# A change to a kernel

A Trainium2 kernel in Tile. Each change is traced through the code before it is run; then its result is given, and at the end why.

## The inputs

From the reference program:

~~~python
D_MODEL = 1024
BATCH = 1
SEQ = 1024
DEPTH = 1
D_A = 1024
N_HEADS = 4
HEAD_DIM = D_A // N_HEADS
QK_CONV = 4
CHUNK = 64
D_B = 1024
DW_K = 31
EPS = 1e-6
SPLIT_SIZES = (D_A, D_A, D_A, D_A, N_HEADS, N_HEADS, D_A,
               2 * D_B, D_B,
               D_MODEL, D_MODEL)
N_PROJ = int(sum(SPLIT_SIZES))
SPLIT_POINTS = tuple(int(s) for s in np.cumsum(SPLIT_SIZES)[:-1])
kernel_name = "hybrid_mlstm_conformer_conv_gated_merge"
_first_inputs = setup_inputs
_narrow_inputs = setup_inputs
_drawn_inputs = setup_inputs
def setup_inputs(seed: int = 0) -> dict:
    key = jax.random.key(seed)
    ks = jax.random.split(key, 16)
    L = DEPTH
    nrm = lambda k, shape, scale: jax.random.normal(k, shape, jnp.float32) * scale
    f_bias = jnp.tile(jnp.linspace(3.0, 6.0, N_HEADS, dtype=jnp.float32), (L, 1))
    b_if = jnp.concatenate([nrm(ks[3], (L, N_HEADS), 0.1),
                            f_bias + nrm(ks[4], (L, N_HEADS), 0.1)], axis=-1)
    return {
        "x": nrm(ks[0], (BATCH, SEQ, D_MODEL), 1.0),
        "norm_g": 1.0 + nrm(ks[1], (L, D_MODEL), 0.02),
        "w_in": nrm(ks[2], (L, D_MODEL, N_PROJ), D_MODEL ** -0.5),
        "b_if": b_if,
        "conv_qk_w": nrm(ks[5], (L, QK_CONV, 2 * D_A), QK_CONV ** -0.5),
        "conv_qk_b": nrm(ks[6], (L, 2 * D_A), 0.02),
        "mhn_g": 1.0 + nrm(ks[7], (L, D_A), 0.02),
        "dw_w": nrm(ks[8], (L, DW_K, D_B), DW_K ** -0.5),
        "dw_b": nrm(ks[9], (L, D_B), 0.02),
        "ln_g": 1.0 + nrm(ks[10], (L, D_B), 0.02),
        "ln_b": nrm(ks[11], (L, D_B), 0.02),
        "w_pa": nrm(ks[12], (L, D_A, D_MODEL), D_A ** -0.5),
        "w_pb": nrm(ks[13], (L, D_B, D_MODEL), D_B ** -0.5),
        "w_out": nrm(ks[14], (L, D_MODEL, D_MODEL), D_MODEL ** -0.5),
        "final_g": 1.0 + nrm(ks[15], (D_MODEL,), 0.02),
    }
def setup_inputs(seed=0):
    import zlib
    import numpy as np
    out = dict(_first_inputs(seed))
    spreads = {}
    factors = {'norm_g': 5.851,
     'conv_qk_b': 200.0,
     'mhn_g': 140.405,
     'dw_b': 7.698,
     'ln_g': 133.176,
     'ln_b': 126.552,
     'final_g': 23.367}
    for name, (base, spread) in spreads.items():
        noise = np.random.default_rng([zlib.crc32(name.encode()), seed]).standard_normal(out[name].shape)
        drawn = base * np.exp(spread * noise) if base else spread * noise
        out[name] = __import__('jax').numpy.asarray(drawn.astype(out[name].dtype))
    for name, factor in factors.items():
        out[name] = (out[name] * factor).astype(out[name].dtype)
    return out
def setup_inputs(seed=0):
    out = dict(_narrow_inputs(seed))
    wider = {'mhn_g': 4.65, 'ln_g': 4.65, 'ln_b': 4.67, 'final_g': 3.21}
    for name, times in wider.items():
        mean = out[name].mean()
        out[name] = (mean + times * (out[name] - mean)).astype(out[name].dtype)
    return out
def setup_inputs(seed=0):
    import zlib
    import numpy as np
    out = dict(_drawn_inputs(seed))
    spreads = {}
    factors = {}
    for name, (base, spread) in spreads.items():
        noise = np.random.default_rng([zlib.crc32(name.encode()), seed]).standard_normal(out[name].shape)
        drawn = base * np.exp(spread * noise) if base else spread * noise
        out[name] = __import__('jax').numpy.asarray(drawn.astype(out[name].dtype))
    for name, factor in factors.items():
        out[name] = (out[name] * factor).astype(out[name].dtype)
    return out
~~~

## The kernel

This version passes the check below.

~~~python
from contextlib import ExitStack, nullcontext
from itertools import chain, islice
import concourse.bass as bass
import concourse.tile as tile
from concourse import mybir
from concourse.masks import make_identity
from concourse._compat import with_exitstack
F32 = mybir.dt.float32
F32R = mybir.dt.float32r
AF = mybir.ActivationFunctionType
ALU = mybir.AluOpType
PSUM = bass.MemoryType.PSUM
DRAM = bass.MemoryType.DRAM
P = 128
S = 1024
D = 1024
KT = D // P
TT = S // P
H = 4
DH = 256
CS = 256
NC = S // CS
KQ = 4
KD = 31
EPS = 1e-6
BIG = 1e30
PASSES = ((0, 0), (0, 1), (1, 0))
LATER = 1200
VW = DH + 2
VN = DH + 2 * H
Q0, K0, V0, O0, IF0, ZA0, GA0_, GB0_, ZB0, MA0, MB0 = (
    0, 1024, 2048, 3072, 4096, 4104, 5128, 6152, 7176, 8200, 9224)
DMA_LOW = "tsb"
ORDER = ("q0 mb0 k0 ma0 gb1 ga1 q1 o0 za0 k1 mb1 gb2 ga2 ma1 q2 o1 za1 k2 gb3 ga3 mb2 q3 o2 za2 k3 ma2 "
         "zb0 zb1 zb2 zb3 o3 za3 mb3 ma3")
LN_AT = 27
@with_exitstack
def kernel_body(ctx: ExitStack, tc: tile.TileContext, x, norm_g, w_in, b_if, conv_qk_w, conv_qk_b,
                      mhn_g, dw_w, dw_b, ln_g, ln_b, w_pa, w_pb, w_out, final_g, out):
    nc = tc.nc
    x, out = x[0], out[0]
    w_in, w_pa, w_pb, w_out = w_in[0], w_pa[0], w_pb[0], w_out[0]
    def pool(name, bufs=1, **kw):
        cm = tc.tile_pool(name=name, bufs=bufs, **kw)
        return cm, cm.__enter__()
    def close(cm):
        cm.__exit__(None, None, None)
    cpool = ctx.enter_context(tc.tile_pool(name="cpool", bufs=1))
    dpool = ctx.enter_context(tc.tile_pool(name="dpool", bufs=1, space=DRAM))
    ms_cm, ms_pool = pool("ms_pool", bufs=4, space=PSUM)
    pj_cm, pj_pool = pool("pj_pool", bufs=2, space=PSUM)
    state = {"pj": pj_pool, "ms": ms_pool, "tail": None}
    def pj(name):
        return state["pj"].tile([P, S], F32, tag="pj", name=name)
    def ms(name, shape=None):
        return state["ms"].tile(shape or [P, 512], F32, tag="ms", name=name)
    dram = lambda name, shape: dpool.tile(shape, F32, name=name)
    c_dram, q_dram, k_dram, g_dram, u_dram, oa_dram, sga_dram, sgb_dram, m1_dram, z_dram = (
        dram(n, [KT, P, S]) for n in ("c_dram", "q_dram", "k_dram", "g_dram", "u_dram", "oa_dram", "sga_dram", "sgb_dram", "m1_dram", "z_dram"))
    v_dram = dram("v_dram", [H, S, DH])
    s1_dram = dram("s1_dram", [P, S])
    r_dram = dram("r_dram", [H, S])
    ac_dram = dram("ac_dram", [H, NC])
    mu_dram = dram("mu_dram", [2, TT, P])
    ident = cpool.tile([P, P], F32, name="ident")
    make_identity(nc, ident)
    ones = cpool.tile([P, 2], F32, name="ones")
    nc.gpsimd.memset(ones, 1.0)
    half = cpool.tile([P, TT], F32, name="half")
    nc.gpsimd.memset(half, -0.5)
    bif = cpool.tile([H, 2], F32, name="bif")
    par = cpool.tile([P, 112], F32, name="par")
    dww = cpool.tile([P, 2 * 124], F32, name="dww")
    cols = cpool.tile([P, TT, 4, H], F32, name="cols")
    acb = cpool.tile([P, H, NC], F32, name="acb")
    cw = lambda k, t: par[:, k * 16 + t:k * 16 + t + 1]
    cb = lambda t: par[:, 64 + t:65 + t]
    mg = lambda t: par[:, 80 + t:81 + t]
    db = lambda t: par[:, 88 + t:89 + t]
    lg = lambda t: par[:, 96 + t:97 + t]
    lb = lambda t: par[:, 104 + t:105 + t]
    dw = lambda k, t: dww[:, k * KT + t:k * KT + t + 1]
    def split(hi, lo, src):
        ins = nc.scalar.copy(hi, src)
        nc.vector.tensor_tensor(lo, src, hi.bitcast(F32), op=ALU.subtract)
        return ins
    def mm3(ps, pairs, first=True, last=True, lo_last=False):
        todo = [(a[p], b[q]) for a, b in pairs for p, q in PASSES]
        if lo_last:
            todo = [(a[p], b[q]) for p, q in PASSES for a, b in pairs]
        for j, (a, b) in enumerate(todo):
            nc.tensor.matmul(ps, a, b, start=(first and j == 0), stop=(last and j == len(todo) - 1))
    hb_cm, hb_pool = pool("hb_pool", side="right", reuse_waits="tile")
    hb = hb_pool.tile([P, 4, 2, 4, 512], F32R, name="hb")
    wq_cm, wq = pool("wq", side="right", reuse_waits="tile")
    def hpair(k, sl):
        hf, a = divmod(sl.start, 512)
        b = a + sl.stop - sl.start
        blk = 2 * hf + k // 4
        return hb[:, blk, 0, k % 4, a:b], hb[:, blk, 1, k % 4, a:b]
    jobs = []
    def load_v(n, l):
        h, r = jobs[n]["h"], jobs[n]["rawv"]
        rows = slice(l * 4 * P, (l + 1) * 4 * P)
        nc.sync.dma_start(r[:, l, :, 0:DH],
                          w_in[rows, V0 + h * DH:V0 + (h + 1) * DH].rearrange("(k p) c -> p k c", p=P))
        if h == 0:
            nc.sync.dma_start(r[:, l, :, DH:VN],
                              w_in[rows, IF0:IF0 + 2 * H].rearrange("(k p) c -> p k c", p=P))
    def load(n):
        if n < len(jobs) and "raw" not in jobs[n]:
            j = jobs[n]
            if n == 0:
                raw = state["st"].tile([P, 8 * VN], F32, name="raw0")
            else:
                raw = wq.tile([P, 4 * 512], F32, tag="raw", name=f"raw{n}", bufs=2)
            j["raw"] = raw
            if j["kind"] == "v":
                j["nv"] = VN if n == 0 else DH
                j["rawv"] = raw.rearrange("p (l k c) -> p l k c", l=2, k=4)
                if n:
                    load_v(n, 0)
                    load_v(n, 1)
            else:
                r = raw.rearrange("p (b k c) -> p b k c", b=4, k=4)
                j["rawb"] = raw.rearrange("p (b n) -> p b n", b=4)
                for b, (t, l) in enumerate(((1, 0), (0, 0), (0, 1), (1, 1))):
                    c0 = j["c"][t]
                    nc.sync.dma_start(r[:, b, :, :], w_in[l * 4 * P:(l + 1) * 4 * P, c0:c0 + P].rearrange(
                        "(k p) c -> p k c", p=P))
    def halves(n, tag):
        return [wq.tile([P, 2 * 512], F32R, tag=x, name=f"{x}{n}{tag}", bufs=4) for x in ("hi", "lo")]
    def prep_v(n, l):
        j = jobs[n]
        load(n)
        two = halves(n, l) if n else [state["st"].tile([P, 4 * VN], F32R, name=f"{x}0_{l}") for x in ("hi", "lo")]
        hi, lo = [t.rearrange("p (k c) -> p k c", k=4) for t in two]
        split(hi, lo, j["rawv"][:, l])
        j[l] = (hi, lo)
    def prep(n):
        if n >= len(jobs):
            return
        j = jobs[n]
        if j["kind"] == "v":
            for l in range(2):
                prep_v(n, l)
                yield
            return
        raw = j["rawb"]
        def pair(tag, src):
            nb = src.shape[1]
            hi, lo = [t[:, 0:nb * 512].rearrange("p (b n) -> p b n", b=nb) for t in halves(n, tag)]
            if tag in DMA_LOW and not j["plain"]:
                nc.scalar.copy(hi, src)
                nc.scalar.activation(lo, hi.bitcast(F32), AF.Copy, scale=-1.0)
                nc.gpsimd.dma_start(lo, src, accum_op=ALU.add)
            else:
                split(hi, lo, src)
            return [tuple(t[:, b].rearrange("p (k c) -> p k c", k=4) for t in (hi, lo)) for b in range(nb)]
        if j["plain"]:
            a21, a11 = pair("a", raw[:, 0:2])
            yield
            a12, a22 = pair("b", raw[:, 2:4])
            j["w"] = ((a11, a12), (a21, a22))
            return
        yield
        a11, a12 = pair("a", raw[:, 1:3])
        sm = [wq.tile([P, 2, 512], F32, tag="sum", name=f"sum{n}_{i}", bufs=2) for i in range(2)]
        nc.vector.tensor_tensor(sm[0][:, 0], raw[:, 0], raw[:, 3], op=ALU.add)
        nc.vector.tensor_tensor(sm[0][:, 1], sm[0][:, 0], raw[:, 1], op=ALU.add)
        yield
        s1, s2 = pair("t", sm[0])
        nc.vector.tensor_tensor(sm[1][:, 0], raw[:, 0], raw[:, 1], op=ALU.add)
        nc.vector.tensor_tensor(sm[1][:, 1], sm[0][:, 1], raw[:, 2], op=ALU.add)
        yield
        s3, s4 = pair("s", sm[1])
        yield
        (a22,) = pair("b", raw[:, 3:4])
        j["w"] = (a11, a12, s1, s2, s3, s4, a22)
    def startup(st_pool):
        gr = st_pool.tile([1, D], F32, name="gr")
        one_row = st_pool.tile([1, P], F32, name="one_row")
        nc.gpsimd.memset(one_row, 1.0)
        xts, evac, scaled = {}, {}, {}
        after = lambda ins: tc.issue_after(ins.ins) if ins is not None else nullcontext()
        def load_x(t):
            if t < TT:
                xts[t] = st_pool.tile([P, D], F32, tag="xt", name=f"xt{t}", bufs=4)
                nc.sync.dma_start(xts[t], x[t * P:(t + 1) * P, :])
        load_x(0)
        nc.sync.dma_start(gr, norm_g[0:1, :])
        load(0)
        load_v(0, 0)
        load_x(1)
        load_v(0, 1)
        load_x(2)
        ng = [ms("ng0"), ms("ng1")]
        for hf in range(2):
            nc.tensor.matmul(ng[hf], one_row, gr[:, hf * 512:(hf + 1) * 512], start=True, stop=True)
        for t in range(TT):
            load_x(t + 3)
            xt = xts.pop(t)
            sq = st_pool.tile([P, D], F32, tag="sq", name=f"sq{t}")
            ss = st_pool.tile([P, 1], F32, tag="ss", name=f"ss{t}", bufs=2)
            with after(evac.get(t - 2)):
                nc.scalar.activation(sq, xt, AF.Square, accum_out=ss)
            rs = st_pool.tile([P, 1], F32, tag="rs", name=f"rs{t}", bufs=2)
            with after(scaled.get(t - 1)):
                nc.vector.tensor_scalar(rs, ss, 1.0 / D, EPS, op0=ALU.mult, op1=ALU.add)
            nc.gpsimd.tensor_tensor(rs, rs, half[:, 0:1], op=ALU.pow)
            hn = st_pool.tile([P, D], F32, tag="hn", name=f"hn{t}", bufs=2)
            for hf in range(2):
                hs = slice(hf * 512, (hf + 1) * 512)
                scaled[t] = nc.vector.scalar_tensor_tensor(hn[:, hs], xt[:, hs], rs, ng[hf], op0=ALU.mult, op1=ALU.mult)
            ps = pj(f"xT{t}")
            for k in range(KT):
                nc.tensor.transpose(ps[:, k * P:(k + 1) * P], hn[:, k * P:(k + 1) * P], ident)
            if t < 2:
                with after(scaled[t]):
                    prep_v(0, t)
            hv = hb[:, 2 * (t // 4):2 * (t // 4) + 2, :, :, (t % 4) * P:(t % 4 + 1) * P]
            psv = ps.rearrange("p (l k c) -> p l k c", l=2, k=4)
            evac[t] = split(hv[:, :, 0], hv[:, :, 1], psv)
            yield
    def load_params(st_pool):
        ra = st_pool.tile([112, P], F32, name="ra")
        nc.sync.dma_start(ra[0:64, :], conv_qk_w[0].rearrange("k (t p) -> (k t) p", p=P))
        for r0, n, src in ((64, 16, conv_qk_b), (80, 8, mhn_g), (88, 8, dw_b), (96, 8, ln_g), (104, 8, ln_b)):
            nc.sync.dma_start(ra[r0:r0 + n, :], src[0].rearrange("(t p) -> t p", p=P))
        nc.sync.dma_start(bif, b_if[0].rearrange("(j h) -> h j", h=H))
        rd = st_pool.tile([124, 2, P], F32, name="rd")
        dsrc = dw_w[0].rearrange("k (t p) -> (k t) p", p=P)
        for j in range(2):
            nc.sync.dma_start(rd[:, j, :], dsrc[j * 124:(j + 1) * 124, :])
        ps = ms("par_ps")
        nc.tensor.transpose(ps[:, 0:112], ra, ident[0:112, 0:112])
        for j in range(2):
            nc.tensor.transpose(ps[:, 112 + j * 124:112 + (j + 1) * 124], rd[:, j, :], ident[0:124, 0:124])
        nc.vector.tensor_copy(par, ps[:, 0:112])
        nc.vector.tensor_copy(dww, ps[:, 112:360])
    ift = cpool.tile([P, TT, 2 * H], F32, name="ift")
    def v_job(n, h):
        j = jobs[n]
        nv = DH if h else VN
        v_rows = v_dram[h].rearrange("(g t p) c -> g p t c", g=2, p=P)
        def wpair(k):
            hi, lo = j[k // 4]
            return hi[:, k % 4, :], lo[:, k % 4, :]
        if h == 0:
            for t in range(TT):
                if t:
                    state["start"](t + 1)
                if t % 4 == 0:
                    vt = state["st"].tile([P, 4, DH], F32, tag="vt", name=f"vt0_{t}", bufs=2)
                ps = ms(f"v0_{t}")
                sl = slice(t * P, (t + 1) * P)
                mm3(ps[:, 0:nv], [(hpair(k, sl), wpair(k)) for k in range(KT)], lo_last=t < 2)
                nc.scalar.copy(vt[:, t % 4, :], ps[:, 0:DH])
                nc.vector.tensor_copy(ift[:, t, :], ps[:, DH:nv])
                if t % 4 == 3:
                    nc.sync.dma_start(v_rows[t // 4], vt)
                yield
            return
        for g in ((1, 0) if h == H - 1 else (0, 1)):
            vt = state["tmp"].tile([P, 4, DH], F32, tag="tmp", name=f"vt{h}_{g}", bufs=5)
            for i in range(4):
                t = g * 4 + i
                if i % 2 == 0:
                    ps = state["qb"].tile([P, 2, DH], F32, tag="qb", name=f"v{h}_{t}")
                mm3(ps[:, i % 2, :], [(hpair(k, slice(t * P, (t + 1) * P)), wpair(k)) for k in range(KT)])
                yield
                if i % 2:
                    nc.scalar.copy(vt[:, i - 1:i + 1, :], ps)
            nc.sync.dma_start(v_rows[g], vt)
    def gates():
        g_cm, gp = pool("gp", reuse_waits="tile")
        row = lambda n: gp.tile([H, S], F32, name=n)
        ir, fr, ab, e, u, w = (row(n) for n in ("ir", "fr", "ab", "er", "ur", "wr"))
        st = gp.tile([P, S], F32, name="gst")
        nc.gpsimd.memset(st, 0.0)
        on = gp.tile([H, NC, CS], F32, name="onr")
        nc.gpsimd.memset(on, 1.0)
        nc.gpsimd.memset(on[:, :, 0:1], 0.0)
        for j, dst in ((0, ir), (1, fr)):
            for hf in range(2):
                ps = ms(f"ifT{j}{hf}")
                for t in range(4):
                    nc.tensor.transpose(ps[0:H, t * P:(t + 1) * P], ift[:, hf * 4 + t, j * H:(j + 1) * H], ident)
                nc.scalar.activation(dst[:, hf * 512:(hf + 1) * 512], ps[0:H, :], AF.Identity, bias=bif[:, j:j + 1])
        nc.scalar.activation(ab, fr, AF.Abs)
        nc.scalar.activation(e, ab, AF.Exp, scale=-1.0)
        nc.vector.tensor_scalar(u, e, 1.0, None, op0=ALU.add)
        nc.scalar.activation(ab, u, AF.Ln)
        nc.vector.tensor_scalar(w, u, -1.0, None, op0=ALU.add)
        nc.vector.tensor_tensor(w, e, w, op=ALU.subtract)
        nc.vector.reciprocal(u, u)
        nc.vector.tensor_tensor(w, w, u, op=ALU.mult)
        nc.vector.tensor_tensor(ab, ab, w, op=ALU.add)
        lf = fr
        nc.vector.scalar_tensor_tensor(lf, fr, 0.0, ab, op0=ALU.min, op1=ALU.subtract)
        m, b = ab, w
        nc.vector.tensor_tensor_scan(m, lf, ir, 0.0, op0=ALU.add, op1=ALU.max)
        nc.vector.tensor_tensor_scan(b, on.rearrange("p c s -> p (c s)"), lf, 0.0, op0=ALU.mult, op1=ALU.add)
        R = e
        nc.vector.tensor_tensor(R, b, m, op=ALU.subtract)
        nc.sync.dma_start(r_dram, R)
        C = u
        nc.vector.tensor_tensor(C, ir, b, op=ALU.subtract)
        nc.vector.tensor_copy(st[0:H, :], C)
        for c in range(NC):
            sl = slice(c * CS, (c + 1) * CS)
            if c:
                nc.scalar.activation(st[32:32 + H, sl], R[:, sl], AF.Exp, bias=m[:, c * CS - 1:c * CS])
            if c < NC - 1:
                nc.scalar.activation(st[64:64 + H, sl], C[:, sl], AF.Exp, bias=R[:, (c + 1) * CS - 1:(c + 1) * CS])
        nc.scalar.activation(st[96:96 + H, :], m, AF.Exp, scale=-1.0)
        yield
        for hf in range(2):
            ps = ms(f"gT{hf}")
            for t in range(4):
                nc.tensor.transpose(ps[:, t * P:(t + 1) * P], st[:, (hf * 4 + t) * P:(hf * 4 + t + 1) * P], ident)
            nc.vector.tensor_copy(cols[:, hf * 4:hf * 4 + 4],
                                  ps.rearrange("p (t q y) -> p t q y", t=4, q=4)[:, :, :, 0:H])
        ac = gp.tile([H, NC], F32, name="ac_s")
        nc.vector.tensor_copy(ac, st[32:32 + H, :].rearrange("p (c s) -> p c s", c=NC)[:, :, CS - 1:CS].rearrange(
            "p c s -> p (c s)"))
        nc.sync.dma_start(ac_dram, ac)
        nc.sync.dma_start(acb.rearrange("p h c -> p (h c)"),
                          ac_dram.rearrange("h c -> (h c)").unsqueeze(0).broadcast_to([P, H * NC]))
        close(g_cm)
    def sums(ext):
        later = []
        for k in range(4):
            r = wq.tile([P, 4 * 512], F32, tag="raw", name=f"tr{k}", bufs=2).rearrange("p (b n) -> p b n", b=4)
            nc.vector.tensor_tensor(r, hb[:, :, 0, k, :].bitcast(F32), hb[:, :, 1, k, :].bitcast(F32), op=ALU.add)
            if k % 2 == 0:
                t1 = wq.tile([P, 2, 512], F32, tag="sum", name=f"t1_{k}", bufs=2)
                later.append(t1)
            u = t1[:, k % 2]
            t3 = wq.tile([P, 4 * 512], F32, tag="raw", name=f"t3_{k}", bufs=2).rearrange("p (b n) -> p b n", b=4)[:, 0:3]
            nc.vector.tensor_tensor(u, r[:, 0], r[:, 2], op=ALU.subtract)
            nc.vector.tensor_tensor(t3[:, 0], r[:, 3], r[:, 2], op=ALU.subtract)
            nc.vector.scalar_tensor_tensor(t3[:, 1], u, -1.0, r[:, 3], op0=ALU.mult, op1=ALU.subtract)
            nc.vector.scalar_tensor_tensor(t3[:, 2], t3[:, 1], -1.0, r[:, 1], op0=ALU.mult, op1=ALU.subtract)
            split(ext[:, :, 0, k, :], ext[:, :, 1, k, :], t3)
            yield
        for k in (0, 2):
            split(hb[:, 2, 0, k:k + 2, :], hb[:, 2, 1, k:k + 2, :], later[k // 2])
        yield
    def product(ps, a, b, first, last):
        for k in range(4):
            for p, q in PASSES:
                nc.tensor.matmul(ps, a[p][:, k, :], b[:, q, k, :], start=(first and k == 0 and p == 0 and q == 0),
                                 stop=(k == 3 and p == 1), skip_group_check=True)
    def quad(n, dst, emit):
        j = jobs[n]
        bank = lambda name: state["qb"].tile([P, 512], F32, tag="qb", name=f"{name}{n}")
        if j["plain"]:
            for t in range(2):
                for hf in range(2):
                    ps = bank(f"c{t}{hf}")
                    for l in range(2):
                        product(ps, j["w"][t][l], hb[:, 2 * hf + l], l == 0, l == 1)
                        yield
                    emit(t, hf, ps, False)
            return
        ext = state["ext"]
        b11, b21, t1, b22 = (hb[:, i] for i in range(4))
        t3, t2, t4 = (ext[:, i] for i in range(3))
        a11, a12, s1, s2, s3, s4, a22 = j["w"]
        X, Z = bank("x"), bank("z")
        product(X, a11, b11, True, False)
        yield
        if state["tail"]:
            state["tail"]()
        nc.scalar.copy(dst(0, 0), X)
        product(Z, s1, t1, True, False)
        yield
        nc.scalar.copy(dst(1, 1), Z)
        product(X, s2, t2, False, False)
        yield
        nc.scalar.copy(dst(0, 1), X)
        W = bank("w")
        product(W, a12, b21, True, True)
        yield
        nc.vector.tensor_tensor(dst(0, 0), W, dst(0, 0), op=ALU.add)
        emit(0, 0, dst(0, 0), False)
        product(X, s3, t3, False, False)
        yield
        nc.vector.scalar_tensor_tensor(dst(1, 1), X, -1.0, dst(1, 1), op0=ALU.mult, op1=ALU.subtract)
        emit(1, 1, dst(1, 1), False)
        product(Z, s4, b22, False, True)
        yield
        nc.vector.tensor_tensor(dst(0, 1), Z, dst(0, 1), op=ALU.add)
        emit(0, 1, dst(0, 1), False)
        def tail():
            product(X, a22, t4, False, True)
            emit(1, 0, X, True)
        state["tail"] = tail
    HF = (slice(0, 512), slice(512, 1024))
    sgn = lambda neg: -1.0 if neg else 1.0
    def pairs_of(tags, n, bufs=5):
        return [state["tmp"].tile([P, S], F32, tag="tmp", name=f"{tags}{n}_{t}", bufs=bufs) for t in range(2)]
    def act_job(n, func, store=None, keep=None, by=None):
        t = pairs_of("f", n)
        seen = [0, 0]
        def emit(j, hf, src, neg):
            nc.scalar.activation(t[j][:, HF[hf]], src, func, scale=sgn(neg))
            seen[j] += 1
            if seen[j] == 2:
                if by:
                    b = by(j)
                    nc.vector.tensor_tensor(t[j], t[j], b, op=ALU.mult)
                if store:
                    (nc.sync if by else nc.scalar).dma_start(store(j), t[j])
        if keep:
            state[keep] = t
        return quad(n, lambda j, hf: t[j][:, HF[hf]], emit)
    def qk_job(n, h, which):
        raw = pairs_of("qr", n)
        acc = pairs_of("qa", n)
        seen = [0, 0]
        def conv(j):
            t = which * 8 + h * 2 + j
            nc.scalar.activation(acc[j], raw[j], AF.Identity, bias=cb(t), scale=cw(KQ - 1, t))
            for s in range(1, KQ):
                nc.vector.scalar_tensor_tensor(acc[j][:, s:], raw[j][:, 0:S - s], cw(KQ - 1 - s, t), acc[j][:, s:],
                                               op0=ALU.mult, op1=ALU.add)
            nc.scalar.activation(acc[j], acc[j], AF.Silu)
            nc.scalar.dma_start((q_dram, k_dram)[which][2 * h + j], acc[j])
        dst = lambda j, hf: raw[j][:, HF[hf]]
        def emit(j, hf, src, neg):
            if neg:
                nc.scalar.activation(dst(j, hf), src, AF.Copy, scale=sgn(neg))
            seen[j] += 1
            if seen[j] == 2:
                conv(j)
        return quad(n, dst, emit)
    def glu_job(n, c0):
        cv = state["cv"]
        us = []
        for j in range(2):
            u = cv.tile([P, KD - 1 + S], F32, tag="u", name=f"u{c0 + j}", bufs=2)
            nc.gpsimd.memset(u[:, 0:KD - 1], 0.0)
            us.append(u)
        seen = [0, 0]
        dst = lambda j, hf: us[j][:, KD - 1 + hf * 512:KD - 1 + (hf + 1) * 512]
        def conv(c, u):
            acc = cv.tile([P, S], F32, tag="acc", name=f"acc{c}", bufs=1)
            with tc.high_priority(offset=-LATER):
                nc.vector.tensor_scalar(acc, u[:, 0:S], dw(0, c), db(c), op0=ALU.mult, op1=ALU.add)
                for k in range(1, KD):
                    nc.vector.scalar_tensor_tensor(acc, u[:, k:k + S], dw(k, c), acc, op0=ALU.mult, op1=ALU.add)
                nc.sync.dma_start(c_dram[c], acc)
                if c == 0:
                    nc.sync.dma_start(s1_dram, acc)
                else:
                    nc.gpsimd.dma_start(s1_dram, acc, accum_op=ALU.add)
        def emit(j, hf, src, neg):
            sg = state["sg"][j][:, HF[hf]]
            if neg:
                nc.vector.scalar_tensor_tensor(dst(j, hf), src, -1.0, sg, op0=ALU.mult, op1=ALU.mult)
            else:
                nc.vector.tensor_tensor(dst(j, hf), src, sg, op=ALU.mult)
            seen[j] += 1
            if seen[j] == 2:
                conv(c0 + j, us[j])
        return quad(n, dst, emit)
    def add(name, fn, base, i, plain=False):
        n = len(jobs)
        jobs.append(dict(kind="q", name=name, c=(base + 2 * i * P, base + (2 * i + 1) * P),
                         plain=plain, fn=fn))
        return n
    def add_v(h):
        jobs.append(dict(kind="v", h=h, name="v", fn=lambda n: v_job(n, h)))
    kinds = dict(
        q=(Q0, lambda i: lambda n: qk_job(n, i, 0)),
        k=(K0, lambda i: lambda n: qk_job(n, i, 1)),
        o=(O0, lambda i: lambda n: act_job(n, AF.Sigmoid, keep="gate")),
        za=(ZA0, lambda i: lambda n: act_job(n, AF.Silu, store=lambda j: g_dram[2 * i + j],
                                             by=lambda j: state["gate"][j])),
        gb=(GB0_, lambda i: lambda n: act_job(n, AF.Sigmoid, keep="sg")),
        ga=(GA0_, lambda i: lambda n: glu_job(n, 2 * i)),
        mb=(MB0, lambda i: lambda n: act_job(n, AF.Sigmoid, store=lambda j: sgb_dram[2 * i + j])),
        ma=(MA0, lambda i: lambda n: act_job(n, AF.Sigmoid, store=lambda j: sga_dram[2 * i + j])),
        zb=(ZB0, lambda i: lambda n: act_job(n, AF.Silu, store=lambda j: z_dram[2 * i + j])))
    def add_q(name):
        base, fn = kinds[name[:-1]]
        i = int(name[-1])
        add(name, fn(i), base, i, plain=name in ("gb0", "ga0"))
    add_v(0)
    add_q("gb0")
    add_q("ga0")
    for h in range(1, H):
        add_v(h)
    for name in ORDER.split():
        add_q(name)
    def token_stat(acc, n):
        ps = ms(f"tstat{n}")
        for t in range(TT):
            nc.tensor.matmul(ps[:, 2 * t:2 * t + 2], acc[:, t * P:(t + 1) * P], ones, start=True, stop=True)
        st = lns.tile([P, TT], F32, name=f"tst{n}")
        return ps[:, 0:2 * TT].rearrange("p (t o) -> p t o", o=2)[:, :, 0:1].rearrange("p t o -> p (t o)"), st
    def to_row(st, n, dst):
        ps = ms(f"trow{n}")
        nc.tensor.transpose(ps[0:TT, 0:P], st, ident)
        rw = lns.tile([TT, P], F32, tag="rw", name=f"rw{n}", bufs=1)
        nc.vector.tensor_copy(rw, ps[0:TT, 0:P])
        nc.sync.dma_start(mu_dram[n], rw)
        nc.sync.dma_start(dst, mu_dram[n].rearrange("t p -> (t p)").unsqueeze(0).broadcast_to([P, S]))
    def load_c(c, n):
        if c >= KT:
            return None, None
        ct = state["cv"].tile([P, KD - 1 + S], F32, tag="u", name=f"ct{n}_{c}", bufs=2)[:, 0:S]
        nc.sync.dma_start(ct, c_dram[c])
        z = None
        if n:
            z = state["tmp"].tile([P, S], F32, tag="tmp", name=f"z{c}", bufs=5)
            nc.sync.dma_start(z, z_dram[c])
        return ct, z
    def layer_norm():
        sv = lns.tile([P, S], F32, name="sv")
        s1 = state["cv"].tile([P, KD - 1 + S], F32, tag="u", name="s1", bufs=2)[:, 0:S]
        nc.sync.dma_start(s1, s1_dram)
        yield
        ps, st = token_stat(s1, 0)
        nc.vector.tensor_scalar(st, ps, 1.0 / D, None, op0=ALU.mult)
        yield
        mu = state["cv"].tile([P, S], F32, tag="acc", name="mu", bufs=1)
        to_row(st, 0, mu)
        yield
        yield
        ahead = load_c(0, 0)
        for c in range(KT):
            ct = ahead[0]
            ahead = load_c(c + 1, 0)
            nc.vector.tensor_tensor(ct, ct, mu, op=ALU.subtract)
            if c == 0:
                nc.scalar.activation(sv, ct, AF.Square)
            else:
                nc.scalar.activation(ct, ct, AF.Square)
                nc.vector.tensor_tensor(sv, sv, ct, op=ALU.add)
            yield
        yield
        ps, st = token_stat(sv, 1)
        nc.vector.tensor_scalar(st, ps, 1.0 / D, EPS, op0=ALU.mult, op1=ALU.add)
        nc.gpsimd.tensor_tensor(st, st, half, op=ALU.pow)
        yield
        to_row(st, 1, sv)
        yield
        ahead = load_c(0, 1)
        for c in range(KT):
            ct, z = ahead
            ahead = load_c(c + 1, 1)
            nc.vector.tensor_tensor(ct, ct, mu, op=ALU.subtract)
            nc.vector.tensor_tensor(ct, ct, sv, op=ALU.mult)
            nc.scalar.activation(ct, ct, AF.Silu, bias=lb(c), scale=lg(c))
            nc.vector.tensor_tensor(z, z, ct, op=ALU.mult)
            nc.sync.dma_start(u_dram[c], z)
            yield
    def run_job(n, *others):
        load(n + 1)
        side = [prep(n + 1) if n + 1 < len(jobs) else iter(()), *others]
        for step, _ in enumerate(jobs[n]["fn"](n)):
            if step > 1:
                for g in side:
                    next(g, None)
        for _ in side[0]:
            pass
    st_cm, st_pool = pool("st_pool", reuse_waits="tile")
    warm = ms("warm")
    for _ in range(11):
        nc.tensor.transpose(warm[:, 0:P], ident, ident)
    state["st"] = st_pool
    gen = startup(st_pool)
    def start(t):
        next(gen, None)
        if t == 4:
            load_params(st_pool)
    state["start"] = start
    start(0)
    start(1)
    run_job(0)
    close(st_cm)
    close(pj_cm)
    close(ms_cm)
    ms_cm, state["ms"] = pool("ms2_pool", bufs=2, space=PSUM)
    qb_cm, state["qb"] = pool("qb", bufs=6, space=PSUM)
    lns_cm, lns = pool("lns", reuse_waits="tile")
    tmp_cm, state["tmp"] = pool("tmp", reuse_waits="tile")
    cv_cm, state["cv"] = pool("cv", reuse_waits="tile")
    gate_steps = gates()
    next(gate_steps)
    run_job(1)
    next(gate_steps, None)
    ext_cm, ext_pool = pool("ext_pool", reuse_waits="tile")
    state["ext"] = ext_pool.tile([P, 3, 2, 4, 512], F32R, name="ext")
    run_job(2)
    tsums = sums(state["ext"])
    run_job(3, islice(tsums, 4))
    run_job(4)
    run_job(5, chain([0] * 2, tsums))
    ln = layer_norm()
    for n in range(6, len(jobs)):
        run_job(n, *([ln] if n >= 6 + LN_AT else []))
    state["tail"]()
    for _ in ln:
        pass
    close(ext_cm)
    close(cv_cm)
    close(tmp_cm)
    close(lns_cm)
    close(qb_cm)
    close(ms_cm)
    close(wq_cm)
    close(hb_cm)
    ms_cm, state["ms"] = pool("ms3_pool", bufs=4, space=PSUM)
    pj_cm, state["pj"] = pool("pj2_pool", bufs=2, space=PSUM)
    wp_cm, wpool = pool("wpool", reuse_waits="tile")
    yp_cm, yp = pool("yp", reuse_waits="tile")
    u2_cm, u2p = pool("u2p", side="right", reuse_waits="tile")
    mp_cms, (mpt, mpm, mpa, mp) = zip(*[pool(n, side="right", reuse_waits="tile") for n in ("mpt", "mpm", "mpa", "mp")])
    mask = mp.tile([P, CS], F32, name="mask")
    nc.gpsimd.memset(mask, BIG)
    nc.gpsimd.affine_select(mask, mask, pattern=[[1, CS]], compare_op=ALU.is_ge, fill=-BIG, base=0,
                            channel_multiplier=-1)
    def w_cm(w, c0):
        return lambda raw: nc.sync.dma_start(raw.rearrange("p (k c) -> p k c", k=KT),
                                             w[:, c0:c0 + P].rearrange("(k p) c -> p k c", p=P))
    def w_half(w, c0, j):
        return lambda raw: nc.sync.dma_start(raw.rearrange("p (k c) -> p k c", k=4),
                                             w[j * 4 * P:(j + 1) * 4 * P, c0:c0 + DH].rearrange("(k p) c -> p k c", p=P))
    slots = [w_cm(w_pb, d * P) for d in range(KT)] + [w_cm(w_pa, d * P) for d in range(KT)]
    slots += [w_half(w_out, n * DH, j) for n in range(D // DH) for j in range(2)]
    raws, splits, done = {}, {}, set()
    def do_load(i):
        if i < len(slots) and i not in raws and i not in done:
            raws[i] = wpool.tile([P, KT * P], F32, tag="wr", name=f"wr{i}", bufs=2)
            slots[i](raws[i])
    def do_split(i):
        if i < len(slots) and i not in done:
            do_load(i)
            done.add(i)
            hi, lo = [wpool.tile([P, KT * P], F32R, tag=x, name=f"{x}{i}", bufs=3) for x in ("whi", "wlo")]
            split(hi, lo, raws.pop(i))
            splits[i] = (hi, lo)
    def ahead(i, n):
        for j in range(i, i + n + 1):
            do_split(j)
        do_load(i + n + 1)
    def proj(i, name, rhs):
        do_split(i)
        wv = [v.rearrange("p (k c) -> p k c", k=KT) for v in splits.pop(i)]
        ps = pj(name)
        for hf in range(2):
            sl = slice(hf * 512, (hf + 1) * 512)
            pairs = [((wv[0][:, k, :], wv[1][:, k, :]), rhs(k, sl)) for k in range(KT)]
            for k in range(0, KT, 2):
                mm3(ps[:, sl], pairs[k:k + 2], first=k == 0, last=k == KT - 2)
                yield
        return ps
    def mlstm(h, c):
        sl = slice(c * CS, (c + 1) * CS)
        t0 = 2 * c
        n = f"{h}_{c}"
        L = {}
        col = lambda qn, j: cols[:, t0 + j, qn, h:h + 1]
        sides = lambda name: state.setdefault((name, h), None)
        def loads():
            rb = mpa.tile([P, CS], F32, tag="rb", name=f"rb{n}", bufs=2)
            nc.sync.dma_start(rb, r_dram[h:h + 1, sl].broadcast_to([P, CS]))
            q, k, v = [mpa.tile([P, 2, CS], F32, tag=x, name=f"{x}{n}", bufs=2) for x in "qkv"]
            for dst, src in ((q, q_dram), (k, k_dram)):
                nc.sync.dma_start(dst, src[2 * h:2 * h + 2, :, sl].rearrange("d p s -> p d s"))
            nc.sync.dma_start(v, v_dram[h, sl, :].rearrange("(j p) e -> p j e", p=P))
            L.update(rb=rb, q=q, k=k, v=v)
        def prepare():
            rb, q, k, v = (L[x] for x in ("rb", "q", "k", "v"))
            qh, ql, kh, kl = [mpt.tile([P, 2, CS], F32R, tag=x, name=f"{x}{n}", bufs=2) for x in ("qh", "ql", "kh", "kl")]
            nc.scalar.activation(qh, q, AF.Copy, scale=DH ** -0.5)
            nc.vector.scalar_tensor_tensor(ql, q, DH ** -0.5, qh.bitcast(F32), op0=ALU.mult, op1=ALU.subtract)
            split(kh, kl, k)
            dm = mpm.tile([P, 3 * P], F32, tag="dm", name=f"dm{n}", bufs=2)
            nc.vector.scalar_tensor_tensor(dm[:, 0:CS], rb, col(0, 0), mask, op0=ALU.add, op1=ALU.min)
            nc.vector.scalar_tensor_tensor(dm[:, CS:], rb[:, P:], col(0, 1), mask[:, 0:P], op0=ALU.add, op1=ALU.min)
            nc.scalar.activation(dm, dm, AF.Exp)
            vh, vl = [mpm.tile([P, 2, VW], F32R, tag=x, name=f"{x}{n}", bufs=2) for x in ("vh", "vl")]
            split(vh[:, :, 0:DH], vl[:, :, 0:DH], v)
            nc.gpsimd.memset(vh[:, :, DH:DH + 1].bitcast(F32), 1.0)
            nc.gpsimd.memset(vh[:, :, DH + 1:VW].bitcast(F32), 0.0)
            nc.gpsimd.memset(vl[:, :, DH:VW].bitcast(F32), 0.0)
            L.update(qh=qh, ql=ql, kh=kh, kl=kl, dm=dm, vh=vh, vl=vl)
        def scores():
            qh, ql, kh, kl, dm = (L[x] for x in ("qh", "ql", "kh", "kl", "dm"))
            sc = ms(f"sc{n}")
            for (a, b), ks, qs in (((0, CS), slice(0, P), slice(0, CS)), ((CS, 3 * P), slice(P, CS), slice(P, CS))):
                mm3(sc[:, a:b], [((kh[:, d, ks], kl[:, d, ks]), (qh[:, d, qs], ql[:, d, qs])) for d in range(2)])
            nc.vector.tensor_tensor(dm, sc[:, 0:3 * P], dm, op=ALU.mult)
            ph, pl = [mpm.tile([P, 3 * P], F32R, tag=x, name=f"{x}{n}", bufs=2) for x in ("ph", "pl")]
            split(ph, pl, dm)
            L.update(ph=ph, pl=pl, inter=[])
        def inter():
            qh, ql = L["qh"], L["ql"]
            for j in range(2 if c else 0):
                tsl = slice(j * P, (j + 1) * P)
                cs = state["C", h]
                ip = ms(f"ip{n}_{j}")
                mm3(ip[:, 0:VW], [((qh[:, d, tsl], ql[:, d, tsl]), (cs[1][:, d, :], cs[2][:, d, :]))
                                  for d in range(2)])
                it = mpm.tile([P, VW], F32, tag="inter", name=f"inter{n}_{j}", bufs=4)
                nc.scalar.activation(it, ip[:, 0:VW], AF.Copy, scale=col(1, j))
                L["inter"].append(it)
        def keys():
            if c == NC - 1:
                return
            k = L["k"]
            kwh = mpm.tile([P, 2, DH], F32R, tag="kwh", name=f"kwh{n}")
            kwl = mpm.tile([P, 2, DH], F32R, tag="kwl", name=f"kwl{n}")
            for j in range(2):
                tp = ms(f"kt{n}_{j}")
                for d in range(2):
                    nc.tensor.transpose(tp[:, d * P:(d + 1) * P], k[:, d, j * P:(j + 1) * P], ident)
                nc.scalar.activation(kwh[:, j, :], tp[:, 0:DH], AF.Copy, scale=col(2, j))
                nc.vector.scalar_tensor_tensor(kwl[:, j, :], tp[:, 0:DH], col(2, j), kwh[:, j, :].bitcast(F32),
                                               op0=ALU.mult, op1=ALU.subtract)
            L.update(kwh=kwh, kwl=kwl)
        def values():
            ph, pl, vh, vl = (L[x] for x in ("ph", "pl", "vh", "vl"))
            num = mp.tile([P, 2, VW], F32, tag="num", name=f"num{n}", bufs=2)
            L["num"] = num
            for j in range(2):
                np_ = ms(f"np{n}_{j}")
                bl = [(slice(0, P), 0)] if j == 0 else [(slice(P, CS), 0), (slice(CS, 3 * P), 1)]
                mm3(np_[:, 0:VW], [((ph[:, b], pl[:, b]), (vh[:, sj, :], vl[:, sj, :])) for b, sj in bl])
                if c:
                    nc.vector.tensor_tensor(num[:, j, :], np_[:, 0:VW], L["inter"][j], op=ALU.add)
                else:
                    nc.scalar.copy(num[:, j, :], np_[:, 0:VW])
        def update():
            if c < NC - 1:
                kwh, kwl, vh, vl = (L[x] for x in ("kwh", "kwl", "vh", "vl"))
                a = h % 2
                if c:
                    cf, ch, cl = state["C", h]
                else:
                    cf = mp.tile([P, 2, VW], F32, tag=f"cf{a}", name=f"cf{h}")
                    ch = mp.tile([P, 2, VW], F32R, tag=f"ch{a}", name=f"ch{h}")
                    cl = mp.tile([P, 2, VW], F32R, tag=f"cl{a}", name=f"cl{h}")
                for d in range(2):
                    up = ms(f"up{n}_{d}")
                    ds_ = slice(d * P, (d + 1) * P)
                    mm3(up[:, 0:VW], [((kwh[:, j, ds_], kwl[:, j, ds_]), (vh[:, j, :], vl[:, j, :]))
                                      for j in range(2)])
                    if c:
                        nc.vector.scalar_tensor_tensor(cf[:, d, :], cf[:, d, :], acb[:, h, c:c + 1], up[:, 0:VW],
                                                       op0=ALU.mult, op1=ALU.add)
                    else:
                        nc.scalar.copy(cf[:, d, :], up[:, 0:VW])
                split(ch, cl, cf)
                state["C", h] = (cf, ch, cl)
            num = L["num"]
            r = mp.tile([P, 2], F32, tag="r", name=f"r{n}", bufs=2)
            den = num[:, :, DH:DH + 1].rearrange("p j o -> p (j o)")
            nc.vector.scalar_tensor_tensor(r, den, -1.0, den, op0=ALU.mult, op1=ALU.max)
            nc.vector.tensor_tensor(r, r, cols[:, t0:t0 + 2, 3, h:h + 1].rearrange("p j o -> p (j o)"), op=ALU.max)
            nc.vector.reciprocal(r, r)
            ss = mp.tile([P, 2], F32, tag="ssm", name=f"ssm{n}", bufs=2)
            nrm = mp.tile([P, 2, DH], F32, tag="nrm", name=f"nrm{n}", bufs=2)
            for j in range(2):
                nc.scalar.activation(nrm[:, j, :], num[:, j, 0:DH], AF.Square, scale=r[:, j:j + 1],
                                     accum_out=ss[:, j:j + 1])
            nc.gpsimd.tensor_scalar(ss, ss, 1.0 / DH, EPS, op0=ALU.mult, op1=ALU.add)
            nc.gpsimd.tensor_tensor(ss, ss, half[:, 0:2], op=ALU.pow)
            nc.gpsimd.tensor_tensor(ss, ss, r, op=ALU.mult)
            for j in range(2):
                nc.vector.tensor_scalar(nrm[:, j, :], num[:, j, 0:DH], ss[:, j:j + 1], None, op0=ALU.mult)
            L["nrm"] = nrm
            gate = mp.tile([P, 2, CS], F32, tag="gate", name=f"gate{n}", bufs=2)
            nc.sync.dma_start(gate, g_dram[2 * h:2 * h + 2, :, sl].rearrange("d p s -> p d s"))
            L["gate"] = gate
        def finish():
            nrm, gate = L["nrm"], L["gate"]
            op = ms(f"op{n}")
            for d in range(2):
                for j in range(2):
                    nc.tensor.transpose(op[:, d * CS + j * P:d * CS + (j + 1) * P], nrm[:, j, d * P:(d + 1) * P], ident)
            for d in range(2):
                nc.vector.scalar_tensor_tensor(gate[:, d, :], op[:, d * CS:(d + 1) * CS], mg(h * 2 + d),
                                               gate[:, d, :], op0=ALU.mult, op1=ALU.mult)
            nc.gpsimd.dma_start(oa_dram[h * 2:h * 2 + 2, :, sl].rearrange("d p s -> p d s"), gate)
        return dict(l=loads, p=prepare, s=scores, i=inter, k=keys, v=values, u=update, f=finish)
    chunks = [mlstm(h, c) for g in (0, 2) for c in range(NC) for h in (g, g + 1)]
    def stages():
        at = lambda i, s: chunks[i][s] if 0 <= i < len(chunks) else None
        for i in range(len(chunks) + 1):
            for f in (at(i - 1, "v"), at(i - 1, "u"), at(i + 2, "l"), at(i, "s"), None, at(i, "k"), at(i + 1, "p"), None,
                      at(i - 2, "f"), None, at(i, "i")):
                yield f
        yield chunks[-1]["f"]
    u2 = []
    def u2_tile(c):
        ut = u2p.tile([P, 2, S], F32R, tag="u2", name=f"u2_{c}", bufs=KT)
        raw = yp.tile([P, S], F32, tag="st", name=f"ur{c}", bufs=2)
        nc.sync.dma_start(raw, u_dram[c])
        split(ut[:, 0, :], ut[:, 1, :], raw)
        u2.append(ut)
    m1 = [None] * KT
    def y_b():
        for d in range(KT):
            sg = yp.tile([P, S], F32, tag="st", name=f"sgb{d}", bufs=2)
            nc.sync.dma_start(sg, sgb_dram[d])
            ps = yield from proj(d, f"yb{d}", rhs=lambda k, sl: (u2[k][:, 0, sl], u2[k][:, 1, sl]))
            if state.get("oap"):
                m1[d] = state["oap"].tile([P, S], F32, name=f"m1k{d}")
                nc.vector.tensor_tensor(m1[d], ps, sg, op=ALU.mult)
            else:
                nc.vector.tensor_tensor(sg, ps, sg, op=ALU.mult)
                nc.gpsimd.dma_start(m1_dram[d], sg)
    chunks[0]["l"]()
    chunks[1]["l"]()
    do_load(0)
    chunks[0]["p"]()
    yb = y_b()
    ny = 0
    last = False
    for i, f in enumerate(stages()):
        if f is not None:
            f()
        elif i > 22:
            for _ in range(1 if ny % 8 else 1):
                next(yb, None)
                if ny % 8 == 0:
                    ahead(ny // 8, 1)
                ny += 1
        if 2 <= i < 2 + KT:
            u2_tile(i - 2)
        if i == 12:
            do_split(0)
    for cm in mp_cms[::-1]:
        close(cm)
    oa_cm, oap = pool("oap", side="right", reuse_waits="tile")
    state["oap"] = oap
    oa = [oap.tile([P, 2, S], F32R, name=f"oa{d}") for d in range(KT - 1, -1, -1)][::-1]
    def oa_tile(d):
        raw = oap.tile([P, S], F32, tag="oar", name=f"oar{d}", bufs=2)
        nc.sync.dma_start(raw, oa_dram[d])
        split(oa[d][:, 0, :], oa[d][:, 1, :], raw)
    todo = list(range(KT))
    for _ in range(3):
        oa_tile(todo.pop(0))
    for _ in yb:
        if ny % 8 == 0:
            ahead(ny // 8, 1)
        ny += 1
        if todo:
            oa_tile(todo.pop(0))
    while todo:
        oa_tile(todo.pop(0))
    def run(gen, i):
        while True:
            try:
                next(gen)
            except StopIteration as e:
                return e.value
            ahead(i, 1)
    mrg = []
    p_o = 2 * KT
    for d in range(KT):
        i = KT + d
        sg = yp.tile([P, S], F32, tag="st", name=f"sga{d}", bufs=2)
        nc.sync.dma_start(sg, sga_dram[d])
        if m1[d] is None:
            m1[d] = yp.tile([P, S], F32, tag="m1", name=f"m1_{d}", bufs=2)
            nc.sync.dma_start(m1[d], m1_dram[d])
        ps = run(proj(i, f"ya{d}", rhs=lambda k, sl: (oa[k][:, 0, sl], oa[k][:, 1, sl])), i)
        mt = u2p.tile([P, 2, S], F32R, tag="u2", name=f"mrg{d}", bufs=KT)
        for hf in range(2):
            sl = slice(hf * 512, (hf + 1) * 512)
            nc.vector.tensor_tensor(sg[:, sl], ps[:, sl], sg[:, sl], op=ALU.mult)
            nc.vector.tensor_tensor(sg[:, sl], sg[:, sl], m1[d][:, sl], op=ALU.add)
            split(mt[:, 0, sl], mt[:, 1, sl], sg[:, sl])
        mrg.append(mt)
    close(oa_cm)
    r_cm, rp = pool("rp", side="right", reuse_waits="tile")
    res = rp.tile([P, TT, D], F32, name="res")
    for t in range(TT):
        nc.sync.dma_start(res[:, t, :], x[t * P:(t + 1) * P, :])
    fg = yp.tile([P, S], F32, tag="st", name="fg", bufs=2)
    nc.sync.dma_start(fg, final_g.unsqueeze(0).broadcast_to([P, D]))
    junk = rp.tile([P, DH], F32, name="junk")
    ss = rp.tile([P, TT, 4], F32, name="fss")
    rs = rp.tile([P, TT], F32, name="frs")
    for n in range(4):
        i = p_o + 2 * n
        w2 = []
        for j in range(2):
            do_split(i + j)
            w2.append([v.rearrange("p (k c) -> p k c", k=4) for v in splits.pop(i + j)])
        sl = slice(n * DH, (n + 1) * DH)
        def mm(ps, t, k0, k1):
            tsl = slice(t * P, (t + 1) * P)
            mm3(ps[:, 0:DH], [((mrg[k][:, 0, tsl], mrg[k][:, 1, tsl]), (w2[k // 4][0][:, k % 4, :], w2[k // 4][1][:, k % 4, :]))
                              for k in range(k0, k1)], first=k0 == 0, last=k1 == KT)
        pss = {}
        if n == 0:
            for t in range(4):
                pss[t] = ms(f"out{n}_{t}")
                mm(pss[t], t, 0, KT - 1)
        for t in range(TT):
            if t in pss:
                ps = pss[t]
                mm(ps, t, KT - 1, KT)
            else:
                ps = ms(f"out{n}_{t}")
                mm(ps, t, 0, KT)
            if t == 0:
                ahead(i, 2)
            r = res[:, t, sl]
            nc.vector.tensor_tensor(r, ps[:, 0:DH], r, op=ALU.add)
            nc.scalar.activation(junk, r, AF.Square, accum_out=ss[:, t, n:n + 1])
            nc.vector.tensor_tensor(r, r, fg[:, sl], op=ALU.mult)
            if n == 2:
                nc.vector.tensor_reduce(rs[:, t:t + 1], ss[:, t, 0:3], axis=mybir.AxisListType.X, op=ALU.add)
                nc.vector.tensor_scalar(rs[:, t:t + 1], rs[:, t:t + 1], 1.0 / D, EPS, op0=ALU.mult, op1=ALU.add)
            if n == 3:
                st = rs[:, t:t + 1]
                nc.gpsimd.tensor_scalar(st, ss[:, t, 3:4], 1.0 / D, st, op0=ALU.mult, op1=ALU.add)
                nc.gpsimd.tensor_tensor(st, st, half[:, 0:1], op=ALU.pow)
                cut = 384 if t == TT - 1 else D
                nc.scalar.activation(res[:, t, 0:cut], res[:, t, 0:cut], AF.Copy, scale=st)
                if cut < D:
                    nc.vector.tensor_scalar(res[:, t, cut:D], res[:, t, cut:D], st, None, op0=ALU.mult)
                nc.sync.dma_start(out[t * P:(t + 1) * P, :], res[:, t, :])
    close(r_cm)
    close(u2_cm)
    close(yp_cm)
    close(wp_cm)
    close(pj_cm)
    close(ms_cm)
_INS = ['x', 'norm_g', 'w_in', 'b_if', 'conv_qk_w', 'conv_qk_b', 'mhn_g', 'dw_w', 'dw_b', 'ln_g', 'ln_b',
        'w_pa', 'w_pb', 'w_out', 'final_g']
_OUTS = [((1, 1024, 1024), 'float32')]
def kernel(**inputs):
    import numpy as _np
    import concourse.bacc as _bacc
    import concourse.tile as _tile
    from concourse import mybir as _mybir
    from concourse.bass_utils import run_bass_kernel_spmd as _run
    nc = _bacc.Bacc("TRN2", target_bir_lowering=False, num_devices=1)
    arrays, args = {}, []
    for name in _INS:
        a = _np.ascontiguousarray(inputs[name])
        arrays[f"in_{name}_dram"] = a
        args.append(nc.dram_tensor(f"in_{name}_dram", a.shape, _mybir.dt.from_np(a.dtype), kind="ExternalInput").ap())
    for i, (shape, dtype) in enumerate(_OUTS):
        dt = _mybir.dt.from_np(_np.dtype(dtype))
        args.append(nc.dram_tensor(f"out_{i}_dram", shape, dt, kind="ExternalOutput").ap())
    with _tile.TileContext(nc) as tc:
        kernel_body(tc, *args)
    r = _run(nc, [arrays], core_ids=[0])
    got = tuple(r.results[0][f"out_{i}_dram"] for i in range(len(_OUTS)))
    return got[0]
~~~

## The check

Each version is built for the chip and then run in the instruction-level simulator with its race detector on. The run must end, and the outputs must be finite and agree with the reference within bounds. A version can fail by a data race, a semaphore race, a deadlock, NaN or inf, wrong values, a read of memory that it has not written, or a refusal by the build. The simulator fills memory that was never written with NaN and refuses most reads of bytes that still belong to an earlier tile. Tile gives a tile its slot at its first write; tiles of one tag take their slots in the order in which the code first writes them, while other ready work may be reordered; a deadlock over slots is found when the kernel is built.

## Change 1, to the kernel above

~~~diff
--- before.py
+++ after.py
@@ -31,9 +31,9 @@
 Q0, K0, V0, O0, IF0, ZA0, GA0_, GB0_, ZB0, MA0, MB0 = (
     0, 1024, 2048, 3072, 4096, 4104, 5128, 6152, 7176, 8200, 9224)
 DMA_LOW = "tsb"
-ORDER = ("q0 mb0 k0 ma0 gb1 ga1 q1 o0 za0 k1 mb1 gb2 ga2 ma1 q2 o1 za1 k2 gb3 ga3 mb2 q3 o2 za2 k3 ma2 "
-         "zb0 zb1 zb2 zb3 o3 za3 mb3 ma3")
-LN_AT = 27
+ORDER = ("q0 gb1 ga1 mb0 k0 ma0 q1 mb1 gb2 ga2 k1 o0 za0 q2 ma1 gb3 ga3 k2 mb2 q3 o1 za1 k3 ma2 "
+         "zb0 zb1 zb2 zb3 o2 za2 o3 za3 mb3 ma3")
+LN_AT = 26
 @with_exitstack
 def kernel_body(ctx: ExitStack, tc: tile.TileContext, x, norm_g, w_in, b_if, conv_qk_w, conv_qk_b,
                       mhn_g, dw_w, dw_b, ln_g, ln_b, w_pa, w_pb, w_out, final_g, out):
@@ -438,6 +438,7 @@
         return quad(n, dst, emit)
     def glu_job(n, c0):
         cv = state["cv"]
+        sgs = state["sg"]
         us = []
         for j in range(2):
             u = cv.tile([P, KD - 1 + S], F32, tag="u", name=f"u{c0 + j}", bufs=2)
@@ -457,7 +458,7 @@
                 else:
                     nc.gpsimd.dma_start(s1_dram, acc, accum_op=ALU.add)
         def emit(j, hf, src, neg):
-            sg = state["sg"][j][:, HF[hf]]
+            sg = sgs[j][:, HF[hf]]
             if neg:
                 nc.vector.scalar_tensor_tensor(dst(j, hf), src, -1.0, sg, op0=ALU.mult, op1=ALU.mult)
             else:
@@ -478,7 +479,7 @@
         k=(K0, lambda i: lambda n: qk_job(n, i, 1)),
         o=(O0, lambda i: lambda n: act_job(n, AF.Sigmoid, keep="gate")),
         za=(ZA0, lambda i: lambda n: act_job(n, AF.Silu, store=lambda j: g_dram[2 * i + j],
-                                             by=lambda j: state["gate"][j])),
+                                             by=state["gate"].__getitem__)),
         gb=(GB0_, lambda i: lambda n: act_job(n, AF.Sigmoid, keep="sg")),
         ga=(GA0_, lambda i: lambda n: glu_job(n, 2 * i)),
         mb=(MB0, lambda i: lambda n: act_job(n, AF.Sigmoid, store=lambda j: sgb_dram[2 * i + j])),
@@ -556,7 +557,7 @@
             nc.vector.tensor_tensor(ct, ct, sv, op=ALU.mult)
             nc.scalar.activation(ct, ct, AF.Silu, bias=lb(c), scale=lg(c))
             nc.vector.tensor_tensor(z, z, ct, op=ALU.mult)
-            nc.sync.dma_start(u_dram[c], z)
+            nc.gpsimd.dma_start(u_dram[c], z)
             yield
     def run_job(n, *others):
         load(n + 1)
~~~

### Trace

**1. The diff.**
- `ORDER` is permuted. `LN_AT` goes from 27 to 26. This touches the tags `tmp`, `u`, `acc`, `qb` and the order of DRAM stores and loads.
- `glu_job` takes `sgs = state["sg"]` when called, and `emit` reads `sgs[j]`.
- `za` passes `by=state["gate"].__getitem__` in place of a lambda.
- The store to `u_dram[c]` moves from `nc.sync` to `nc.gpsimd`.

**2. Is the new ORDER complete?** Positions: 0 q0, 1 gb1, 2 ga1, 3 mb0, 4 k0, 5 ma0, 6 q1, 7 mb1, 8 gb2, 9 ga2, 10 k1, 11 o0, 12 za0, 13 q2, 14 ma1, 15 gb3, 16 ga3, 17 k2, 18 mb2, 19 q3, 20 o1, 21 za1, 22 k3, 23 ma2, 24 zb0, 25 zb1, 26 zb2, 27 zb3, 28 o2, 29 za2, 30 o3, 31 za3, 32 mb3, 33 ma3. That is 34 names. The kinds q, k, o, za, mb, ma and zb have indices 0 to 3, while gb and ga have 1 to 3, with index 0 added by `add_q("gb0")` and `add_q("ga0")`. Every DRAM row is still written once. Six jobs precede, so position p is job p+6.

**3. Which gate does each za multiply by?** A non-plain `quad` defers its last quarter: `state["tail"] = tail`, called inside the next job after that job's first product. The tail of za2 therefore runs inside o3. `act_job` is not a generator; it runs `if keep: state[keep] = t` at `jobs[n]["fn"](n)`, so by then `state["gate"]` is already o3's pair. A late lookup would give o3's tiles for j=1. The new `by` is evaluated when `lambda n: act_job(...)` is called for za2, at position 29, when `state["gate"]` holds o2's list. `__getitem__` stays bound to that list object, which no line mutates. za0 binds o0 (11, 12), za1 binds o1 (20, 21), za3 binds o3 (30, 31). No key is missing, because the inner lambda runs only after an o job. A bound method is true, so `if by` and `nc.sync if by` act as before. The hazard of adjacent o2 za2 o3 is met exactly by this binding.

**4. Is o2's own second half finished when za2 uses it?** o2's tail writes `t[1][:, 0:512]` inside za2 before `nc.scalar.copy(dst(0, 0), X)`. The multiply for j=1 is in za2's tail, later in code, and Tile orders it by the tile.

**5. sg.** Pairs are (gb1, ga1), (gb2, ga2), (gb3, ga3), each adjacent, plus gb0, ga0. `glu_job` is called directly after its gb job was called, so `sgs` is the right pair. ga1's tail runs in mb0, ga2's in k1, ga3's in k2; none of those sets `sg`. gb's tail runs in ga, writing the sg[1] left half before ga's emit(1, 1) and tail read that tile.

**6. Convolution order.** `c == 0` writes `s1_dram` plainly in ga0, a plain job with no tail. Chunks 2 to 7 accumulate afterwards in code order. ga1 now comes at job 8. Its `memset(u[:, 0:KD - 1])` on tag `u` (2 slots) needs u0 and u1 released, that is, 31 taps each at low priority. Those taps read only u, `dww`, `par` and `acc`; none waits on ga1. This may stall, but it forms no cycle. The last conv (c = 7) is issued in k2, position 17.

**7. LayerNorm timing against its inputs.** A non-plain quad yields six times; `if step > 1` gives four `next` calls per job. From position 26: calls 1–4 there, 5–8 at 27, 9–12 at 28, 13–16 at 29, 17–20 at 30, 21–24 at 31. Call 1 loads `s1_dram`, written by code at 17 and before. Calls 5–11 read `c_dram` for the first pass, which ends with call 12. Call 13 is the bare yield, 14 the second statistic, 15 the second `to_row`, 16 runs `load_c(0, 1)` and `load_c(1, 1)`, the first reads of `z_dram`. zb3's tail, which stores `z_dram[7]`, is emitted early in position 28. All eight rows are stored in code before call 16, so no read of unwritten DRAM arises.

**8. Can the five `tmp` slots deadlock?** This is the place the new order makes tighter. First writes from 28 on: f(o2)0, f(o2)1, f(za2)0, f(za2)1, then at za2's step 5 z0 and z1. Four are live and z0 is the fifth. z1 needs a release. o2's tile 0 is released by `emit(0, 1)` of za2, which comes later in code but needs only Z, f(za2)0 and o2's tile 0, all placed before z1. z0 is also released by its multiply and store, which need ct0, mu and sv. Neither needs z1, so other ready work frees a slot.
 - Position 30: za2's tail precedes o3's first write and frees o2's and za2's tiles. Then f(o3)0, f(o3)1, z2, z3, z4, z5. Two are held by o3, three rotate among the z tiles.
 - Position 31: f(za3)0 and 1 join o3's pair, making four, with z5 as the fifth. z6 waits for z5, whose consumers use ct5 and no newer tmp tile. z7 waits for z6 likewise, or for o3's tile 0.
 - Position 32: za3's tail comes before mb3's first write.

**9. Does tag `u` close a cycle with `tmp`?** `load_c(c+1)` first writes ct(c+1), which needs ct(c−1) released by `z*ct` of c−1; that z was allocated two loads earlier. Dependencies point backwards only.

**10. The q and k jobs with new neighbours.** A qk job uses four tmp tiles: raw0, raw1, acc0, and acc1, first written in the tail. After ga2 comes k1, after ga3 k2. The sg pair is last read in ga's tail, which precedes k's first copy, so four of five suffice. After q0 comes gb1: q0's acc1 is written before gb1's first tile, and raw1 and acc1 then free by themselves. The two in-flight banks X, Z plus W and the old X fit within the six of `qb`, a sequence unchanged per job.

**11. The store on gpsimd.** `nc.gpsimd.dma_start(u_dram[c], z)` copies F32 SBUF to F32 DRAM, with no cast and no PSUM. The Trainium skill (DMA: Bandwidth & Descriptors) says DMAs are not ordered by queue and only the full completion increment shows the data landed. Here z is a pool tile and `u_dram` a DRAM pool tile, so Tile places the waits: the reuse of z's slot by a later sync load or scalar write waits for the store, and `nc.sync.dma_start(raw, u_dram[c])` in `u2_tile` waits for it too. The gpsimd neighbours are accumulate DMAs on weight halves, disjoint from u. The pow of `st` precedes all eight stores, since sv feeds the ct multiply. Descriptor starvation by VectorE costs only time.

**12. End of the list.** LN ends at call 24, in position 31; later `next(g, None)` calls return None, and `for _ in ln` is empty. ma3's tail is called explicitly before the pools close. No pool size changed, so no space sum is needed.

**13. Weighing.** Values are unchanged: the same operations, with the accumulation order of `s1_dram` kept by chunk. The riskiest new access is za2's deferred gate read inside o3, closed by `by=state["gate"].__getitem__` evaluated at za2's call. Next is z1's slot wait at position 29, closed by the release through za2's `emit(0, 1)`. No fault is found; the forecast is a pass, with residual doubt about the scheduler's slot handling.

Verdict before the run: it passes the check (chance of passing: 90 in 100).

### Result

The version passed the check. It also gave the right result on a Trainium2 chip.

## Why change 1 passed

A near version read memory that it had not written, or went out of bounds:

~~~text
RuntimeError: Attempt to read data for sbuf tensor f36_1_5959 (id: 568) accessed memory that's potentially conflicting with
  - f35_0_5796 (line 403, id: 548)
~~~

From that version to this one:

~~~diff
--- before.py
+++ after.py
@@ -439,4 +439,5 @@
     def glu_job(n, c0):
         cv = state["cv"]
+        sgs = state["sg"]
         us = []
         for j in range(2):
@@ -458,5 +459,5 @@
                     nc.gpsimd.dma_start(s1_dram, acc, accum_op=ALU.add)
         def emit(j, hf, src, neg):
-            sg = state["sg"][j][:, HF[hf]]
+            sg = sgs[j][:, HF[hf]]
             if neg:
                 nc.vector.scalar_tensor_tensor(dst(j, hf), src, -1.0, sg, op0=ALU.mult, op1=ALU.mult)
@@ -479,5 +480,5 @@
         o=(O0, lambda i: lambda n: act_job(n, AF.Sigmoid, keep="gate")),
         za=(ZA0, lambda i: lambda n: act_job(n, AF.Silu, store=lambda j: g_dram[2 * i + j],
-                                             by=lambda j: state["gate"][j])),
+                                             by=state["gate"].__getitem__)),
         gb=(GB0_, lambda i: lambda n: act_job(n, AF.Sigmoid, keep="sg")),
         ga=(GA0_, lambda i: lambda n: glu_job(n, 2 * i)),
~~~

The weakest place is `o2 za2 o3 za3` near the end of the new `ORDER`. A non-plain `quad` leaves its last quarter in `state["tail"]`, and the next job runs it. So za2's `emit(1, 0, X, True)` and its multiply `nc.vector.tensor_tensor(t[j], t[j], b, op=ALU.mult)` for j=1 are emitted inside o3. Calling o3's `act_job` has by then executed `state[keep] = t`, so `state["gate"]` names o3's tiles.

The line that keeps it right is `by=state["gate"].__getitem__`. It is evaluated when za2's lambda is called, and stays bound to o2's list.

The near version has `by=lambda j: state["gate"][j]`. The jobs of `ORDER` start at 6, so za2 is job 35 and o3 is job 36. Its late lookup gives `f36_1`, which o3 has not yet written when za2's tail runs. The simulator names exactly that tile, in conflict with `f35_0`, za2's first tile. The rule comes from the code (a closure looks up when called) and from the message (the read meets another tile's bytes).

The old order had the same lambda, but each za was followed by k1, k2, k3 or mb3, none of which sets `gate`. The `sgs` capture was not needed here: ga1, ga2 and ga3 finish in mb0, k1 and k2, before another gb is called.

The trace in hindsight. Step 3 decided it: it named za2's tail inside o3, the late lookup that would give o3's tile, and the line that binds o2's list. Step 5 rightly found sg safe.

Step 9 is false where it says "Dependencies point backwards only": at za2's last interleaved call, z1's load stands in the code before the releasers that step 8 names, z0's multiply and store and za2's `emit(0, 1)`. Step 2's "Every DRAM row is still written once" is false for `s1_dram`, which chunk 0 writes and chunks 1 to 7 accumulate into.

The passing run settles the doubt over the five `tmp` slots and the two `u` slots: the build found no deadlock. The chip run gave the right result with the store on gpsimd.

To carry over. When jobs that defer their tail into the next job are reordered, check every lookup of shared state made in that tail against what the new next job stores under that key when it is called.
